# A change to a kernel

A Trainium2 kernel in Tile. Each change is traced through the code before it is run; then its result is given, and at the end why.

## The inputs

From the reference program:

~~~python
D_MODEL = 1024
BATCH = 1
SEQ = 512
DEPTH = 1
GRID_W = 64
NA_HEADS = 8
NA_HEAD_DIM = 64
NA_WIDTH = NA_HEADS * NA_HEAD_DIM
NA_WIN_ROWS_MAX = 8
NA_WIN_COLS = 16
MLA_HEADS = 8
MLA_Q_LORA = 256
MLA_KV_LORA = 128
MLA_NOPE_DIM = 64
MLA_ROPE_DIM = 32
MLA_QK_DIM = MLA_NOPE_DIM + MLA_ROPE_DIM
MLA_V_DIM = 64
MLA_WIDTH = MLA_HEADS * MLA_V_DIM
MLA_Q_BLOCK = 128
ROPE_THETA = 10000.0
IN_SIZES = (NA_WIDTH, NA_WIDTH, NA_WIDTH, MLA_Q_LORA, MLA_KV_LORA, MLA_ROPE_DIM, D_MODEL, D_MODEL)
IN_TOTAL = 3 * NA_WIDTH + MLA_Q_LORA + MLA_KV_LORA + MLA_ROPE_DIM + 2 * D_MODEL
FFN_HIDDEN = -(-8 * D_MODEL // (3 * 256)) * 256
DN_ALPHA = (2.0 * DEPTH) ** 0.25
DN_BETA = (8.0 * DEPTH) ** -0.25
LN_EPS = 1e-5
RMS_EPS = 1e-6
kernel_name = "hybrid_na2d_mla_gated_deepnorm_encoder"
_first_inputs = setup_inputs
_narrow_inputs = setup_inputs
~~~

The reference program's inputs, by name, type and shape:

~~~text
x: float32 [1, 512, 1024]
w_in: float32 [1, 1024, 4000]
b_gate: float32 [1, 2048]
na_rpb: float32 [1, 8, 15, 31]
mla_q_norm: float32 [1, 256]
mla_w_uq: float32 [1, 256, 768]
mla_kv_norm: float32 [1, 128]
mla_w_ukv: float32 [1, 128, 1024]
w_branch_na: float32 [1, 512, 1024]
w_branch_mla: float32 [1, 512, 1024]
w_out: float32 [1, 1024, 1024]
ln1_g: float32 [1, 1024]
ln1_b: float32 [1, 1024]
w_ffn_in: float32 [1, 1024, 5632]
w_ffn_out: float32 [1, 2816, 1024]
ln2_g: float32 [1, 1024]
ln2_b: float32 [1, 1024]
~~~

## The kernel

This version passes the check below.

~~~python
from contextlib import ExitStack
import concourse.bass as bass
import concourse.tile as tile
from concourse import mybir
from concourse._compat import with_exitstack
from concourse.masks import make_identity
F32 = mybir.dt.float32
F32R = mybir.dt.float32r
BF16 = mybir.dt.bfloat16
AF = mybir.ActivationFunctionType
ALU = mybir.AluOpType
AX = mybir.AxisListType
PSUM = bass.MemoryType.PSUM
P = 128
D = 1024
T = 512
KC = D // P
NTB = T // P
H = 8
HD = 64
QK = 96
LAT = 416
FF = 2816
NJ = FF // P
GRID_W = 64
ROWS = T // GRID_W
WIN_C = 16
ALPHA = 2.0 ** 0.25
LN_EPS = 1e-5
RMS_EPS = 1e-6
NA_SCALE = HD ** -0.5
MLA_SCALE = QK ** -0.5
MASKED = -1.0e30
WARM = 8
MLA_STEPS = (4, 1)
NA_STEPS = (4, 4, 4)
@with_exitstack
def encoder_block(
    ctx: ExitStack,
    tc: tile.TileContext,
    xT, xr, wlat, wv, wqk, wgb, wga, bgate, nabias, rope, gcols,
    wuq, wukv, wbr_b, wbr_a, wout, ln1, wfi, wfo, ln2, out,
):
    nc = tc.nc
    act, dve, pool, pe = nc.scalar, nc.vector, nc.gpsimd, nc.tensor
    cst = ctx.enter_context(tc.tile_pool(name="cst", bufs=1))
    sb = ctx.enter_context(tc.tile_pool(name="sb", bufs=1))
    ps = ctx.enter_context(tc.tile_pool(name="ps", bufs=1, space=PSUM))
    serial = [0]
    BUFS = dict(raw=2, hi=4, lo=4, X=8, QK=12, V=6, PT=10, SP=6, OT=10, G=8, M=3, Q=4, B=2, s=24, t=3)
    PBUFS = dict(A=3, S=2, T=2, V=1)
    def st(tag, shape, dt=F32):
        serial[0] += 1
        return sb.tile(shape, dt, tag=tag, name=f"{tag}{serial[0]}", bufs=BUFS[tag])
    def pt(tag):
        serial[0] += 1
        return ps.tile([P, 512], F32, tag="ps" + tag, name=f"ps{tag}{serial[0]}", bufs=PBUFS[tag])
    def f(ap):
        return ap.bitcast(F32)
    def split(raw, hi, lo):
        act.activation(hi, raw, AF.Copy)
        dve.tensor_tensor(out=lo, in0=raw, in1=f(hi), op=ALU.subtract)
    class Weights:
        def __init__(self, src, cols=D, step=512, tags=("raw", "hi", "lo")):
            raw = st(tags[0], [P, cols])
            nc.sync.dma_start(out=raw, in_=src)
            self.step, self.parts = step, []
            for c in range(0, cols, step):
                hi = st(tags[1], [P, step], F32R)
                lo = st(tags[2], [P, step], F32R)
                split(raw[:, c:c + step], hi, lo)
                self.parts.append((hi, lo))
        def __call__(self, c0, n):
            hi, lo = self.parts[c0 // self.step]
            c0 %= self.step
            return hi[:, c0:c0 + n], lo[:, c0:c0 + n]
    def mm3(o, a, b, first, last):
        (ah, al), (bh, bl) = a, b
        pe.matmul(o, lhsT=ah, rhs=bh, start=first, stop=False)
        pe.matmul(o, lhsT=ah, rhs=bl, start=False, stop=False)
        pe.matmul(o, lhsT=al, rhs=bh, start=False, stop=last)
    zeros = st("M", [P, 512], BF16)
    dve.memset(zeros, 0.0)
    idle = pt("T")
    for i in range(WARM):
        pe.matmul(idle, lhsT=zeros[:, :P], rhs=zeros, start=True, stop=True)
    ident = cst.tile([P, P], F32, name="ident")
    make_identity(nc, ident)
    half_neg = cst.tile([P, 1], F32, name="half_neg")
    pool.memset(half_neg, -0.5)
    inv_n = cst.tile([P, 2], F32, name="inv_n")
    pool.memset(inv_n[:, 0:1], 1.0 / 256)
    pool.memset(inv_n[:, 1:2], 1.0 / 128)
    def rsqrt_eps(src, eps, n=1):
        v = st("s", [P, n])
        pool.tensor_scalar(out=v, in0=src, scalar1=1.0, scalar2=eps, op0=ALU.mult, op1=ALU.add)
        o = st("s", [P, n])
        pool.tensor_tensor(out=o, in0=v, in1=half_neg.broadcast_to([P, n]), op=ALU.pow)
        return o
    xs = []
    latp = [pt(t) for t in ("A", "A", "A", "V")]
    for c in range(KC // 2):
        xraw = st("V", [P, 2, T])
        wraw = st("raw", [P, 2, LAT])
        if c == 0:
            for k in range(2):
                nc.sync.dma_start(out=wraw[:, k, :], in_=wlat[c][:, k, :])
                for t_ in (slice(0, 256), slice(256, 512)) if k == 0 else (slice(0, 512),):
                    nc.sync.dma_start(out=xraw[:, k, t_], in_=xT[c][:, k, t_])
        else:
            nc.sync.dma_start(out=xraw, in_=xT[c])
            nc.sync.dma_start(out=wraw, in_=wlat[c])
        xh = st("X", [P, 2, T], F32R)
        xl = st("X", [P, 2, T], F32R)
        xs.append((xh, xl))
        for k in range(2):
            wh = st("hi", [P, LAT], F32R)
            wl = st("lo", [P, LAT], F32R)
            split(wraw[:, k, :], wh, wl)
            for t_ in (slice(0, 256), slice(256, 512)) if c == 0 and k == 0 else (slice(0, 512),):
                split(xraw[:, k, t_], xh[:, k, t_], xl[:, k, t_])
            for tb in range(NTB):
                t_ = slice(tb * P, tb * P + P)
                mm3(latp[tb][:, :LAT], (xh[:, k, t_], xl[:, k, t_]), (wh, wl),
                    c == 0 and k == 0, c == KC // 2 - 1 and k == 1)
    def xk(kc, t_=slice(0, T)):
        h_, l_ = xs[kc // 2]
        return h_[:, kc % 2, t_], l_[:, kc % 2, t_]
    rope_sb = cst.tile([P, 2, NTB, 16], F32, name="rope_sb")
    nc.sync.dma_start(out=rope_sb, in_=rope)
    gc = cst.tile([P, 3], F32, name="gc")
    nc.sync.dma_start(out=gc, in_=gcols)
    bg = cst.tile([P, 16], F32, name="bg")
    nc.sync.dma_start(out=bg, in_=bgate)
    bgh = cst.tile([P, 16], F32, name="bgh")
    pool.tensor_scalar(out=bgh, in0=bg, scalar1=0.5, scalar2=0.0, op0=ALU.mult, op1=ALU.add)
    def evac_split(psv, hi, lo, scale=1.0):
        act.activation(hi, psv, AF.Copy if isinstance(scale, float) else AF.Identity, scale=scale)
        dve.scalar_tensor_tensor(out=lo, in0=psv, scalar=scale, in1=f(hi), op0=ALU.mult, op1=ALU.subtract)
    def transposed(tag, width, src):
        o = pt(tag)
        for tb in range(NTB):
            pe.transpose(o[:width, tb * P:tb * P + P], src(tb), ident)
        return o
    def evac_v(o, v):
        pv = o.rearrange("p (g b d) -> p g b d", g=4, b=2)
        vv = v.rearrange("p (g b d) -> p g b d", g=4, b=4)
        act.activation(vv[:, :, 0::3, :], pv, AF.Copy)
        dve.tensor_tensor(out=vv[:, :, 1:3, :], in0=pv, in1=f(vv[:, :, 0::3, :]), op=ALU.subtract)
    def values(vs, tag, stat, nk, mov):
        for tp in range(2):
            o = pt(tag)
            for i in range(2):
                tb = tp * 2 + i
                for kc in range(nk):
                    mm3(o[:, i * 256:i * 256 + 256], stat(kc, slice(tb * P, tb * P + P)), mov(kc),
                        kc == 0, kc == nk - 1)
                    if kc % 2 == 1:
                        yield
            v = st("V", [P, 1024], F32R)
            evac_v(o, v)
            vs.append(v)
    def vstat(vs, kc, hh):
        return vs[kc // 2][:, (kc % 2) * 512 + hh * P:(kc % 2) * 512 + hh * P + P]
    def values_na(half, tag):
        ws = [Weights(wv[half, i]) for i in range(2)]
        yield from values(vna[half], tag, xk, KC, lambda kc: ws[kc // 4]((kc % 4) * 256, 256))
    def values_mla(half):
        vmla[half] = []
        for _ in values(vmla[half], "A", lambda kc, t_: (ckv[0][:, t_], ckv[1][:, t_]), 1,
                        lambda kc: (uv[0][:, half * 256:half * 256 + 256], uv[1][:, half * 256:half * 256 + 256])):
            pass
    def proj_x(src, o):
        w = Weights(src)
        for kc in range(KC):
            mm3(o, w(kc * P, P), xk(kc), kc == 0, kc == KC - 1)
            yield
    gates = []
    ga = {}
    def gate_b(fc):
        o = pt("A")
        yield from proj_x(wgb[fc], o)
        g = st("G", [P, T])
        act.activation(g, o, AF.Tanh, bias=bgh[:, 8 + fc:9 + fc], scale=0.5)
        gates.append(g)
    def gate_a(fc, tag):
        o = pt("A")
        yield from proj_x(wga[fc], o)
        g = st(tag, [P, T])
        act.activation(g, o, AF.Tanh, bias=bgh[:, fc:fc + 1], scale=0.5)
        ga[fc] = g
    def branch(w, fc, ot, o):
        for kc in range(4):
            mm3(o, w(kc * 256 + (fc % 2) * P, P), ot[kc], kc == 0, kc == 3)
            yield
    def branch_b(pair):
        w = Weights(wbr_b[pair])
        for fc in (2 * pair, 2 * pair + 1):
            o = pt("A")
            yield from branch(w, fc, oB, o)
            dve.scalar_tensor_tensor(out=gates[fc], in0=gates[fc], scalar=1.0, in1=o, op0=ALU.add, op1=ALU.mult)
    filler = []
    def pump(n):
        while n > 0 and filler:
            try:
                next(filler[0])
                n -= 1
            except StopIteration:
                filler.pop(0)
    def drain(gen):
        while any(g is gen for g in filler):
            pump(1)
    vna = [[], []]
    filler.append(values_na(0, "S"))
    pump(2)
    uqw = [Weights(wuq[c], 768, 384, ("Q", "PT", "PT")) for c in range(2)]
    ukv_raw = st("Q", [P, 512])
    nc.sync.dma_start(out=ukv_raw, in_=wukv[:, 0:512])
    uk = (cst.tile([P, 512], F32R, name="ukh"), cst.tile([P, 512], F32R, name="ukl"))
    split(ukv_raw, *uk)
    ukv_raw = st("Q", [P, 512])
    nc.sync.dma_start(out=ukv_raw, in_=wukv[:, 512:1024])
    uv = (st("B", [P, 512], F32R), st("B", [P, 512], F32R))
    split(ukv_raw, *uv)
    kr = cst.tile([P, NTB, 32], F32, name="kr")
    latn = []
    for tb in range(NTB):
        ss = st("s", [P, 2])
        junk = st("M", [P, 384])
        act.activation(junk[:, :256], latp[tb][:, 0:256], AF.Square, accum_out=ss[:, 0:1])
        act.activation(junk[:, 256:384], latp[tb][:, 256:384], AF.Square, accum_out=ss[:, 1:2])
        act.activation(kr[:, tb, :], latp[tb][:, 384:416], AF.Copy)
        ms = st("s", [P, 2])
        pool.tensor_tensor(out=ms, in0=ss, in1=inv_n, op=ALU.mult)
        rs = rsqrt_eps(ms, RMS_EPS, 2)
        ln = st("SP", [P, 384])
        dve.tensor_scalar(out=ln[:, 0:256], in0=latp[tb][:, 0:256], scalar1=rs[:, 0:1], scalar2=None, op0=ALU.mult)
        dve.tensor_scalar(out=ln[:, 256:384], in0=latp[tb][:, 256:384], scalar1=rs[:, 1:2], scalar2=None, op0=ALU.mult)
        latn.append(ln)
    kro = cst.tile([P, NTB, 32], F32, name="kro")
    cos, sin = rope_sb[:, 0], rope_sb[:, 1]
    kt = [cst.tile([P, NTB, 16], F32, name=f"kt{i}") for i in range(4)]
    pool.tensor_tensor(out=kt[0], in0=kr[:, :, 0:16], in1=cos, op=ALU.mult)
    pool.tensor_tensor(out=kt[1], in0=kr[:, :, 16:32], in1=sin, op=ALU.mult)
    pool.tensor_tensor(out=kro[:, :, 0:16], in0=kt[0], in1=kt[1], op=ALU.subtract)
    pool.tensor_tensor(out=kt[2], in0=kr[:, :, 16:32], in1=cos, op=ALU.mult)
    pool.tensor_tensor(out=kt[3], in0=kr[:, :, 0:16], in1=sin, op=ALU.mult)
    pool.tensor_tensor(out=kro[:, :, 16:32], in0=kt[2], in1=kt[3], op=ALU.add)
    pump(100)
    filler.append(gate_b(0))
    latT = []
    for c in range(3):
        o = transposed("T", P, lambda tb: latn[tb][:, c * P:c * P + P])
        hi = st("OT", [P, T], F32R)
        lo = st("OT", [P, T], F32R)
        evac_split(o, hi, lo, gc[:, c:c + 1])
        latT.append((hi, lo))
    ckv = latT[2]
    pump(4)
    q_sb = []
    for tb in range(NTB):
        t_ = slice(tb * P, tb * P + P)
        banks = []
        for half in range(2):
            o = pt("A")
            for c in range(2):
                mm3(o[:, :384], (latT[c][0][:, t_], latT[c][1][:, t_]), uqw[c](half * 384, 384), c == 0, c == 1)
            banks.append(o)
        q = st("Q", [P, H, QK])
        act.activation(q[:, 0:6, 0:64], banks[0][:, :384].rearrange("p (h d) -> p h d", h=6), AF.Copy)
        act.activation(q[:, 6:8, 0:64], banks[1][:, :128].rearrange("p (h d) -> p h d", h=2), AF.Copy)
        h0 = banks[1][:, 128:256].rearrange("p (h d) -> p h d", h=H)
        h1 = banks[1][:, 256:384].rearrange("p (h d) -> p h d", h=H)
        cb = rope_sb[:, 0, tb:tb + 1, :].broadcast_to([P, H, 16])
        sbb = rope_sb[:, 1, tb:tb + 1, :].broadcast_to([P, H, 16])
        tmp = st("M", [P, 4, H, 16])
        dve.tensor_tensor(out=tmp[:, 0], in0=h0, in1=cb, op=ALU.mult)
        dve.tensor_tensor(out=tmp[:, 1], in0=h1, in1=sbb, op=ALU.mult)
        dve.tensor_tensor(out=tmp[:, 2], in0=h1, in1=cb, op=ALU.mult)
        dve.tensor_tensor(out=tmp[:, 3], in0=h0, in1=sbb, op=ALU.mult)
        pool.tensor_tensor(out=q[:, :, 64:80], in0=tmp[:, 0], in1=tmp[:, 1], op=ALU.subtract)
        pool.tensor_tensor(out=q[:, :, 80:96], in0=tmp[:, 2], in1=tmp[:, 3], op=ALU.add)
        q_sb.append(q)
    krT = transposed("T", 32, lambda tb: kro[:, tb, :])
    ksets = []
    for i in range(4):
        kh = st("QK", [QK, T], F32R)
        kl = st("QK", [QK, T], F32R)
        if i == 0:
            evac_split(krT[:32, :], kh[64:96, :], kl[64:96, :])
        else:
            act.activation(kh[64:96, :], krT[:32, :], AF.Copy)
            act.activation(kl[64:96, :], f(ksets[0][1][64:96, :]), AF.Copy)
        ksets.append((kh, kl))
    opairs = {}
    def finish_pv(o, name, h, outs):
        if h % 2 == 0:
            opairs[name] = st("M", [P, T])
        opair = opairs[name]
        main = slice(0, 64) if h % 2 == 0 else slice(64, 128)
        rest = slice(64, 128) if h % 2 == 0 else slice(0, 64)
        tmp = st("M", [P, T])
        act.activation(tmp[main, :], o[rest, :], AF.Copy)
        dve.tensor_tensor(out=opair[main, :], in0=o[main, :], in1=tmp[main, :], op=ALU.add)
        if h % 2 == 1:
            hi = st("OT", [P, T], F32R)
            lo = st("OT", [P, T], F32R)
            split(opair, hi, lo)
            outs.append((hi, lo))
    oB = []
    vmla = {}
    qts = {}
    accs = {}
    def mla_keys(pair):
        o = pt("A")
        c_ = slice(pair * P, pair * P + P)
        mm3(o, (uk[0][:, c_], uk[1][:, c_]), ckv, True, True)
        for e in range(2):
            kh, kl = ksets[(2 * pair + e) % 4]
            evac_split(o[e * 64:e * 64 + 64, :], kh[0:64, :], kl[0:64, :])
    def mla_queries(h):
        qT = transposed("T", QK, lambda tb: q_sb[tb][:, h, :])
        qh = st("QK", [QK, T], F32R)
        ql = st("QK", [QK, T], F32R)
        evac_split(qT[:QK, :], qh, ql, MLA_SCALE)
        qts[h] = (qh, ql)
    def mla_scores(h, half):
        kh, kl = ksets[h % 4]
        qh, ql = qts[h]
        probs = []
        for qb in (2 * half, 2 * half + 1):
            t_ = slice(qb * P, qb * P + P)
            s = pt("S")
            mm3(s, (qh[:, t_], ql[:, t_]), (kh, kl), True, True)
            mx = st("s", [P, 1])
            dve.reduce_max(out=mx, in_=s, axis=AX.X, negate=True)
            pr = st("SP", [P, 640])
            sm = st("s", [P, 1])
            act.activation(pr[:, :512], s, AF.Exp, bias=mx, accum_out=sm)
            rc = st("s", [P, 1])
            dve.reciprocal(out=rc, in_=sm)
            pool.tensor_scalar(out=pr[:, :512], in0=pr[:, :512], scalar1=rc, scalar2=0.0, op0=ALU.mult, op1=ALU.add)
            probs.append(pr)
        return probs
    def mla_apply(h, half, probs, steps):
        pts = []
        for kp in range(2):
            o = pt("T")
            for k in range(2):
                for qb in range(2):
                    kc = 2 * kp + k
                    pe.transpose(o[:, k * 256 + qb * P:k * 256 + qb * P + P], probs[qb][:, kc * P:kc * P + P], ident)
            ph = st("PT", [P, T], F32R)
            pl = st("PT", [P, T], F32R)
            evac_split(o, ph, pl)
            pts.append((ph, pl))
        pump(steps[0])
        if half == 0:
            accs[h] = pt("V")
        o = accs[h][:, half * 256:half * 256 + 256]
        for kc in range(NTB):
            v = vstat(vmla[h // 4], kc, h % 4)
            c_ = slice((kc % 2) * 256, (kc % 2) * 256 + 256)
            pe.matmul(o, lhsT=v, rhs=pts[kc // 2][0][:, c_], start=kc == 0, stop=False)
            pe.matmul(o, lhsT=v, rhs=pts[kc // 2][1][:, c_], start=False, stop=kc == NTB - 1)
        if half == 1:
            finish_pv(accs[h], "B", h, oB)
        pump(steps[1])
    oA = []
    qk = {}
    def na_qk(p):
        qo = pt("A")
        yield from proj_x(wqk[2 * p], qo)
        ko = pt("A")
        yield from proj_x(wqk[2 * p + 1], ko)
        for e in range(2):
            m_ = slice(e * 64, e * 64 + 64)
            r_ = slice(64 - e * 64, 128 - e * 64)
            q = st("QK", [P, T], F32R)
            act.activation(q[m_, :], qo[m_, :], AF.Copy, scale=NA_SCALE)
            dve.scalar_tensor_tensor(out=q[r_, :], in0=qo[m_, :], scalar=NA_SCALE, in1=f(q[m_, :]),
                                     op0=ALU.mult, op1=ALU.subtract)
            kh = st("QK", [P, T], F32R)
            act.activation(kh[m_, :], ko[m_, :], AF.Copy)
            act.activation(kh[r_, :], ko[m_, :], AF.Copy)
            kl = st("QK", [P, T], F32R)
            dve.tensor_tensor(out=kl[m_, :], in0=ko[m_, :], in1=f(kh[m_, :]), op=ALU.subtract)
            act.activation(kl[r_, :], f(kl[m_, :]), AF.Copy)
            qk[2 * p + e] = (q, kh, kl)
    def na_scores(h):
        q, kh, kl = qk[h]
        bias = st("B", [P, 3, 256])
        nc.sync.dma_start(out=bias, in_=nabias[h])
        probs = []
        for half in range(2):
            s = pt("S")
            for i in range(2):
                b = half * 2 + i
                k0 = (0, 64, 192, 256)[b]
                t_ = slice(b * P, b * P + P)
                so = s[:, i * 256:i * 256 + 256]
                pe.matmul(so, lhsT=q[:, t_], rhs=kh[:, k0:k0 + 256], start=True, stop=False)
                pe.matmul(so, lhsT=q[:, t_], rhs=kl[:, k0:k0 + 256], start=False, stop=True)
            pr = st("SP", [P, 640])
            z0, z1 = ((256, 576), (0, 320))[half]
            pool.memset(pr[:, z0:z0 + 64], 0.0)
            pool.memset(pr[:, z1:z1 + 64], 0.0)
            pv = pr.rearrange("p (a b) -> p a b", a=2)[:, :, half * 64:half * 64 + 256]
            dve.tensor_tensor(out=pv, in0=s.rearrange("p (a b) -> p a b", a=2),
                              in1=bias[:, half:half + 2, :], op=ALU.add)
            mx = st("s", [P, 2])
            dve.reduce_max(out=mx, in_=pv, axis=AX.X, negate=True)
            sm = st("s", [P, 2])
            for i in range(2):
                act.activation(pv[:, i, :], pv[:, i, :], AF.Exp, bias=mx[:, i:i + 1], accum_out=sm[:, i:i + 1])
            rc = st("s", [P, 2])
            dve.reciprocal(out=rc, in_=sm)
            for i in range(2):
                pool.tensor_scalar(out=pv[:, i, :], in0=pv[:, i, :], scalar1=rc[:, i:i + 1], scalar2=0.0,
                                   op0=ALU.mult, op1=ALU.add)
            probs.append(pr)
        return probs
    def na_apply(h, probs, steps):
        o = pt("T")
        pe.transpose(o[:, 0:128], probs[0][:, 0:128], ident)
        pe.transpose(o[:, 128:256], probs[0][:, 256:384], ident)
        pe.transpose(o[:, 256:384], probs[1][:, 256:384], ident)
        pe.transpose(o[:, 384:512], probs[1][:, 512:640], ident)
        oh = st("PT", [P, T], F32R)
        ol = st("PT", [P, T], F32R)
        evac_split(o, oh, ol)
        pump(steps[2])
        ih = st("PT", [P, T], F32R)
        il = st("PT", [P, T], F32R)
        for n, srcs in enumerate((
            (probs[0][:, 128:256], probs[0][:, 384:512], probs[1][:, 0:128]),
            (probs[0][:, 512:640], probs[1][:, 128:256], probs[1][:, 384:512]),
        )):
            o = pt("T")
            for i, src in enumerate(srcs):
                pe.transpose(o[:, i * P:i * P + P], src, ident)
            evac_split(o[:, 64:320], ih[:, n * 256:n * 256 + 256], il[:, n * 256:n * 256 + 256])
        pump(steps[0])
        o = pt("V")
        plan = [(0, oh, ol, 0, 0), (3, oh, ol, 256, 256), (1, ih, il, 0, 64), (2, ih, il, 256, 192)]
        for n, (c, a, b, c0, q0) in enumerate(plan):
            v = vstat(vna[h // 4], c, h % 4)
            pe.matmul(o[:, q0:q0 + 256], lhsT=v, rhs=a[:, c0:c0 + 256], start=n == 0, stop=False,
                      skip_group_check=True)
            pe.matmul(o[:, q0:q0 + 256], lhsT=v, rhs=b[:, c0:c0 + 256], start=False, stop=n == 3,
                      skip_group_check=True)
        finish_pv(o, "A", h, oA)
        pump(steps[1])
    values_mla(0)
    mla_keys(0)
    mla_queries(0)
    pump(8)
    filler.extend(gate_b(fc) for fc in range(1, KC))
    qk_gens = [na_qk(p) for p in range(4)]
    filler.append(qk_gens[0])
    pending = None
    for h in range(H):
        if h + 1 < H:
            if h % 2 == 1:
                mla_keys((h + 1) // 2)
            mla_queries(h + 1)
        if h == 3:
            values_mla(1)
        for half in range(2):
            probs = mla_scores(h, half)
            if pending:
                mla_apply(*pending, MLA_STEPS)
            pending = (h, half, probs)
    drain(qk_gens[0])
    filler.append(qk_gens[1])
    last = pending
    v1 = values_na(1, "A")
    pending = None
    for h in range(H):
        if h % 2 == 0:
            drain(qk_gens[h // 2])
        if h == 4:
            drain(v1)
        probs = na_scores(h)
        if last:
            mla_apply(*last, (2, 2))
            last = None
            filler.extend((branch_b(0), branch_b(1), qk_gens[2], v1, branch_b(2), qk_gens[3], branch_b(3)))
            filler.extend(gate_a(fc, "Q") for fc in range(4))
        if pending:
            na_apply(*pending, NA_STEPS)
        pending = (h, probs)
    na_apply(*pending, NA_STEPS)
    pump(1000)
    merged = []
    for fc in range(KC):
        if fc not in ga:
            filler.append(gate_a(fc, "M"))
            pump(100)
        g = ga[fc]
        if fc % 2 == 0:
            w = Weights(wbr_a[fc // 2])
        o = pt("A")
        for _ in branch(w, fc, oA, o):
            pass
        dve.scalar_tensor_tensor(out=g, in0=g, scalar=1.0, in1=o, op0=ALU.add, op1=ALU.mult)
        dve.tensor_tensor(out=g, in0=g, in1=gates[fc], op=ALU.add)
        mh = st("QK", [P, T], F32R)
        ml = st("PT", [P, T], F32R)
        split(g, mh, ml)
        merged.append((mh, ml))
    ACC = ("S", "S", "T", "T", "A", "A", "A", "V")
    def project_out(lhs, n, src, tail, early, tag, apart):
        held = {}
        def load(k):
            return held.pop(k) if k in held else Weights(src[k])
        acc = [[pt(ACC[tb * 2 + hf]) for hf in range(2)] for tb in range(NTB)]
        def step(k, w, tb, o, c0, width, first, last):
            t_ = slice(tb * P, tb * P + P)
            mm3(o, (lhs[k][0][:, t_], lhs[k][1][:, t_]), w(c0, width), first, last)
        for k in range(n - tail):
            w = load(k)
            if k > 0 and early:
                held[early[0]] = Weights(src[early[0]], D, D, ("raw", tag, tag))
                early = early[1:]
            for tb in range(NTB):
                for hf in range(2):
                    step(k, w, tb, acc[tb][hf], hf * 512, 512, k == 0, False)
        ws = [load(k) for k in range(n - tail, n)]
        for tb in range(NTB):
            if apart and tb == NTB - 1:
                extra = pt("S")
                pieces = [(acc[tb][0], 0, 512), (acc[tb][1], 512, 512), (extra[:, :256], 768, 256)]
                widths = (512, 256, 256)
            else:
                pieces = [(acc[tb][0], 0, 512), (acc[tb][1], 512, 512)]
                widths = (512, 512)
            for (o, c0, _), width in zip(pieces, widths):
                for k in range(tail):
                    step(n - tail + k, ws[k], tb, o[:, :width], c0, width, k == 0 and c0 == 768, k == tail - 1)
            yield tb, pieces
    def rows(src, tag):
        r = []
        for i in range(4):
            t = st(tag[i], [P, 512])
            nc.gpsimd.dma_start(out=t, in_=src[i].partition_broadcast(P))
            r.append(t)
        return r[0:2], r[2:4]
    def residual_norm(pieces, r, scale, g, b, done=None):
        for o, c0, width in pieces[:2]:
            dve.scalar_tensor_tensor(out=r[c0 // 512], in0=o, scalar=scale, in1=r[c0 // 512],
                                     op0=ALU.mult, op1=ALU.add)
        cuts = [(0, 512), (512, 512)] if len(pieces) == 2 else [(0, 256), (256, 256), (512, 256), (768, 256)]
        stt = st("t", [P, 6 * len(cuts)])
        for i, (c0, width) in enumerate(cuts):
            rv = r[c0 // 512][:, c0 % 512:c0 % 512 + width]
            if c0 == 768:
                dve.scalar_tensor_tensor(out=rv, in0=pieces[2][0], scalar=scale, in1=rv, op0=ALU.mult, op1=ALU.add)
            dve.bn_stats(out=stt[:, 6 * i:6 * i + 6], in_=rv)
        mv = st("s", [P, 2])
        dve.bn_aggr(out=mv, in_=stt.rearrange("p (n s) -> p n s", s=6))
        rs = rsqrt_eps(mv[:, 1:2], LN_EPS)
        for hf in range(2):
            dve.scalar_tensor_tensor(out=r[hf], in0=r[hf], scalar=mv[:, 0:1], in1=g[hf],
                                     op0=ALU.subtract, op1=ALU.mult)
        for c0, width in [(0, 512), (512, 512)] if len(pieces) == 2 else [(0, 512), (512, 256), (768, 256)]:
            hf, c_ = c0 // 512, slice(c0 % 512, c0 % 512 + width)
            dve.scalar_tensor_tensor(out=r[hf][:, c_], in0=r[hf][:, c_], scalar=rs, in1=b[hf][:, c_],
                                     op0=ALU.mult, op1=ALU.add)
            if done:
                done(c0, width, r[hf][:, c_])
    xres = []
    for tb in range(NTB):
        pair = []
        for hf in range(2):
            t = st("OT", [P, 512])
            nc.gpsimd.dma_start(out=t, in_=xr[tb][:, hf * 512:hf * 512 + 512])
            pool.tensor_scalar(out=t, in0=t, scalar1=ALPHA, scalar2=0.0, op0=ALU.mult, op1=ALU.add)
            pair.append(t)
        xres.append(pair)
    g1, b1 = rows(ln1, ("SP",) * 4)
    x1 = []
    x1T = []
    for tb, pieces in project_out(merged, KC, wout, 4, (4, 5, 6), "V", False):
        r = xres[tb]
        residual_norm(pieces, r, 0.5, g1, b1)
        x1.append(r)
        if tb % 2 == 1:
            u_ = slice((tb - 1) * P, (tb + 1) * P)
            for c in range(KC // 2):
                o = pt(("S", "T")[c % 2])
                for k in range(2):
                    fc = 2 * c + k
                    for i in range(2):
                        pe.transpose(o[:, k * 256 + i * P:k * 256 + i * P + P],
                                     x1[tb - 1 + i][fc // 4][:, (fc % 4) * P:(fc % 4) * P + P], ident)
                if tb == 1:
                    hi = st("X", [P, 2, T], F32R)
                    lo = st("X", [P, 2, T], F32R)
                    x1T.append((hi, lo))
                hi, lo = x1T[c]
                ov = o.rearrange("p (k t) -> p k t", k=2)
                act.activation(hi[:, :, u_], ov, AF.Copy)
                dve.tensor_tensor(out=lo[:, :, u_], in0=ov, in1=f(hi[:, :, u_]), op=ALU.subtract)
    for tb in range(NTB):
        for hf in range(2):
            pool.tensor_scalar(out=x1[tb][hf], in0=x1[tb][hf], scalar1=ALPHA, scalar2=0.0,
                               op0=ALU.mult, op1=ALU.add)
    HT = ["G"] * 8 + ["PT"] * 10 + ["QK"] * 12 + ["V2"] * 4 + ["Q"] * 4 + ["SP"] * 2
    SPLIT_FIRST = 1
    def h_slot(j):
        if 13 <= j < 17:
            t = st("V", [P, 2, T], F32R)
            return t[:, 0, :], t[:, 1, :]
        tag = "G" if j < 2 else "PT" if j < 7 else "QK" if j < 13 else "Q" if j < 19 else "G" if j < 21 else "SP"
        return st(tag, [P, T], F32R), st(tag, [P, T], F32R)
    hT = []
    for j in range(NJ):
        ws = [Weights(wfi[2 * j + i]) for i in range(2)]
        os = [pt("A"), pt("A")]
        for u_ in ((slice(0, 256), slice(256, 512)) if j < SPLIT_FIRST else (slice(0, 512),)):
            for o, w in zip(os, ws):
                for kc in range(KC):
                    mm3(o[:, u_], w(kc * P, P),
                        (x1T[kc // 2][0][:, kc % 2, u_], x1T[kc // 2][1][:, kc % 2, u_]), kc == 0, kc == KC - 1)
        sg = st("M", [P, T])
        act.activation(sg, os[0], AF.Silu)
        dve.tensor_tensor(out=sg, in0=sg, in1=os[1], op=ALU.mult)
        hi, lo = h_slot(j)
        split(sg, hi, lo)
        hT.append((hi, lo))
    g2, b2 = rows(ln2, ("OT", "OT", "B", "B"))
    for tb, pieces in project_out(hT, NJ, wfo, 6, (16, 17, 18, 19), "X", True):
        residual_norm(pieces, x1[tb], 1.0, g2, b2,
                      lambda c0, width, y: nc.sync.dma_start(out=out[tb * P:tb * P + P, c0:c0 + width], in_=y))
_INS = ["xT", "xr", "wlat", "wv", "wqk", "wgb", "wga", "bgate", "nabias", "rope", "gcols",
        "wuq", "wukv", "wbr_b", "wbr_a", "wout", "ln1", "wfi", "wfo", "ln2"]
_OUTS = [((T, D), "float32")]
def _layout(inputs):
    import numpy as np
    tok = np.arange(T).reshape(ROWS, GRID_W // 8, 8).transpose(1, 0, 2).reshape(-1)
    x = inputs["x"][0][tok]
    d = {}
    d["xT"] = x.T.reshape(KC // 2, 2, P, T).transpose(0, 2, 1, 3)
    d["xr"] = x.reshape(NTB, P, D)
    w = inputs["w_in"][0]
    def packed(m, cols):
        k, n = m.shape
        return m.reshape(k // P, P, n // cols, cols).transpose(2, 1, 0, 3).reshape(n // cols, P, k // P * cols)
    pe_order = np.concatenate([np.arange(0, 8), np.arange(16, 24), np.arange(8, 16), np.arange(24, 32)])
    latcols = np.concatenate([np.arange(1536, 1920), 1920 + pe_order])
    d["wlat"] = w[:, latcols].reshape(KC // 2, 2, P, LAT).transpose(0, 2, 1, 3)
    v = w[:, 1024:1536].reshape(2, 4, P, 2, 256)
    d["wv"] = v.transpose(3, 0, 2, 1, 4).reshape(2, 2, P, 1024)
    qk = w[:, 0:1024].reshape(D, 2, 4, P).transpose(0, 2, 1, 3).reshape(D, 1024)
    d["wqk"] = packed(qk, P)
    d["wga"] = packed(w[:, 1952:2976], P)
    d["wgb"] = packed(w[:, 2976:4000], P)
    d["bgate"] = inputs["b_gate"][0].reshape(16, P).T
    d["gcols"] = np.concatenate([inputs["mla_q_norm"][0].reshape(2, P), inputs["mla_kv_norm"][0].reshape(1, P)]).T
    uq = inputs["mla_w_uq"][0].reshape(256, H, QK)
    rot = uq[:, :, 64 + pe_order].reshape(256, H, 2, 16).transpose(0, 2, 1, 3).reshape(256, 256)
    d["wuq"] = np.concatenate([uq[:, :, :64].reshape(256, 512), rot], axis=1).reshape(2, P, 768)
    ukv = inputs["mla_w_ukv"][0].reshape(P, H, 2, 64)
    d["wukv"] = ukv.transpose(0, 2, 1, 3).reshape(P, 1024)
    d["wbr_a"] = packed(inputs["w_branch_na"][0], 256)
    d["wbr_b"] = packed(inputs["w_branch_mla"][0], 256)
    d["wout"] = inputs["w_out"][0].reshape(KC, P, D)
    fi = inputs["w_ffn_in"][0].reshape(D, 2, NJ, P).transpose(0, 2, 1, 3).reshape(D, 2 * FF)
    d["wfi"] = packed(fi, P)
    d["wfo"] = inputs["w_ffn_out"][0].reshape(NJ, P, D)
    d["ln1"] = np.stack([inputs["ln1_g"][0], inputs["ln1_b"][0]]).reshape(4, 512)
    d["ln2"] = np.stack([inputs["ln2_g"][0], inputs["ln2_b"][0]]).reshape(4, 512)
    r, c = tok // GRID_W, tok % GRID_W
    freq = np.float32(10000.0) ** (-np.arange(0, 16, 2, dtype=np.float32) / np.float32(16))
    ang = np.concatenate([r[:, None].astype(np.float32) * freq, c[:, None].astype(np.float32) * freq], axis=1)
    tab = np.stack([np.cos(ang), np.sin(ang)]).astype(np.float32)
    d["rope"] = tab.reshape(2, NTB, P, 16).transpose(2, 0, 1, 3)
    rpb = inputs["na_rpb"][0]
    parts = []
    for b, k0 in ((0, 0), (1, 64), (3, 256)):
        q, k = np.arange(b * P, b * P + P)[:, None], np.arange(k0, k0 + 256)[None, :]
        start = np.clip(c[q] - WIN_C // 2, 0, GRID_W - WIN_C)
        inside = (c[k] >= start) & (c[k] < start + WIN_C)
        dr = r[k] - r[q] + 7
        dc = np.where(inside, c[k] - c[q] + WIN_C - 1, 0)
        parts.append(np.where(inside, rpb[:, dr, dc], np.float32(MASKED)))
    d["nabias"] = np.stack(parts, axis=2)
    return d, tok
def kernel(**inputs):
    import numpy as _np
    import concourse.bacc as _bacc
    import concourse.tile as _tile
    from concourse import mybir as _mybir
    from concourse.bass_utils import run_bass_kernel_spmd as _run
    data, tok = _layout({k: _np.asarray(v) for k, v in inputs.items()})
    nc = _bacc.Bacc("TRN2", target_bir_lowering=False, num_devices=1)
    arrays, args = {}, []
    for name in _INS:
        a = _np.ascontiguousarray(data[name])
        arrays[f"in_{name}_dram"] = a
        args.append(nc.dram_tensor(f"in_{name}_dram", a.shape, _mybir.dt.from_np(a.dtype), kind="ExternalInput").ap())
    for i, (shape, dtype) in enumerate(_OUTS):
        dt = _mybir.dt.from_np(_np.dtype(dtype))
        args.append(nc.dram_tensor(f"out_{i}_dram", shape, dt, kind="ExternalOutput").ap())
    with _tile.TileContext(nc) as tc:
        encoder_block(tc, *args)
    r = _run(nc, [arrays], core_ids=[0])
    got = r.results[0]["out_0_dram"]
    y = _np.empty_like(got)
    y[tok] = got
    return y[None]
~~~

## The check

Each version is built for the chip and then run in the instruction-level simulator with its race detector on. The run must end, and the outputs must be finite and agree with the reference within bounds. A version can fail by a data race, a semaphore race, a deadlock, NaN or inf, wrong values, a read of memory that it has not written, or a refusal by the build. The simulator fills memory that was never written with NaN and refuses most reads of bytes that still belong to an earlier tile. Tile gives a tile its slot at its first write; tiles of one tag take their slots in the order in which the code first writes them, while other ready work may be reordered; a deadlock over slots is found when the kernel is built. The race detector takes semaphore waits and drains, with what follows from them, as order. Queue order serves between TensorE's matmuls and transposes, except in the row-tile case below; on another engine it does not order a compute instruction's write after an earlier compute instruction's read, whatever the distance. It also counts as data races, when nothing orders them, two engines on one PSUM bank and 32-partition quadrant, reads included; two matmuls from different row tiles of one tiling mode into one bank and quadrant; and two Pool instructions in which different Q7 cores both read or both write the same 16 partitions, the cores being counted from each operand's start partition. A wait on an engine's compute instruction covers its earlier compute instructions. Most reads of SBUF or PSUM bytes last written under another tensor's name are refused, padding included.

## Change 1, to the kernel above

~~~diff
--- before.py
+++ after.py
@@ -48,7 +48,7 @@
     ps = ctx.enter_context(tc.tile_pool(name="ps", bufs=1, space=PSUM))
     serial = [0]
     BUFS = dict(raw=2, hi=4, lo=4, X=8, QK=12, V=6, PT=10, SP=6, OT=10, G=8, M=3, Q=4, B=2, s=24, t=3)
-    PBUFS = dict(A=3, S=2, T=2, V=1)
+    PBUFS = dict(A=3, S=1, T=3, V=1)
     def st(tag, shape, dt=F32):
         serial[0] += 1
         return sb.tile(shape, dt, tag=tag, name=f"{tag}{serial[0]}", bufs=BUFS[tag])
~~~

### Trace

1. The diff has one hunk.
   - `PBUFS = dict(A=3, S=2, T=2, V=1)` becomes `dict(A=3, S=1, T=3, V=1)`.
   - It touches PSUM tags `psS` (two slots to one) and `psT` (two slots to three). No shape, index or operand changes.

2. Space. `pt` makes `[P, 512]` F32 tiles, 2 KiB per partition, one bank each. The new total is 3+1+3+1 = 8 banks, and the Trainium skill's PSUM page gives 8 banks of 2 KiB per partition. The total is unchanged, so there is no space refusal.

3. The extra T slot. T users are `idle`, `transposed("T", ...)`, `mla_apply`, `na_apply`, the x1 transposes and two entries of `ACC`. No line needs T to have only two slots, so more slots only loosen waits. This closes.

4. Early users of S: does any hold two S tiles at once?
   - `values_na(0, "S")` goes through `values`: for tp = 0 it fills `o` through i = 0, 1 and kc = 0..7, then `evac_v(o, v)` reads it. The tp = 1 tile is first written after that. One live tile suffices.
   - The `pump(2)` after appending it suspends the generator partway through the tp = 0 tile. No other S tile is made before `pump(100)` finishes the generator, because `uqw`, `split` and the latent norm loop use no S. This closes.

5. Attention. In `mla_scores`, `s = pt("S")` is written by `mm3`, then read by `reduce_max` and `act.activation(pr[:, :512], s, AF.Exp...)`. The next qb's S waits only for those reads, which depend on `mx`, `sm` and an SP slot, never on the next S. In `na_scores`, `s` is read by one `dve.tensor_tensor` into `pv`, and the second half's S waits for that read. With one slot these lose overlap but make no cycle. `values_na(1, "A")` uses A.

6. `project_out` is the place where S tiles are held. `ACC = ("S", "S", "T", "T", "A", "A", "A", "V")` and `acc = [[pt(ACC[tb * 2 + hf]) for hf in range(2)] for tb in range(NTB)]`. So acc[0][0] and acc[0][1] are both S, acc[1] is T,T, acc[2] is A,A, and acc[3] is A,V. All eight are accumulated across the k loop. The demand is S=2, T=2, A=3, V=1, which is the old table; the new table offers S=1.

7. First trips with `merged`, n = 8, tail = 4. At k = 0, tb = 0, hf = 0, the matmuls with start true take the only S slot for acc[0][0]. At hf = 1 the first matmul writes acc[0][1], needing that same slot. The slot is released only after every access of acc[0][0], including its k = 1, 2, 3 matmuls, its tail matmuls for k = 4..7, and the first `dve.scalar_tensor_tensor` of `residual_norm`.

8. Could other ready work finish acc[0][0] while acc[0][1] waits? Suppose the scheduler passes over the stalled matmul.
   - `Weights` takes two `hi` and two `lo` tiles per k at step 512, and `hi=4, lo=4`.
   - k = 0 holds slots 0 and 1, k = 1 slots 2 and 3. The k = 2 first part reuses the slot of k = 0 part 0, which is free once all four acc[tb][0] have used it.
   - The k = 2 second part needs the slot of k = 0 part 1. That part is read by the k = 0 matmuls of acc[0][1], which are stalled. So it is never freed.
   - Tiles of one tag are first written in code order, so k = 3 and k = 7 parts queue behind it. Weights 4, 5 and 6 sit in V through `held`, but `ws = [load(k) for k in range(n - tail, n)]` loads k = 7 through hi/lo.

9. The acc[0][0] tail matmuls include k = 7 (`stop` at `k == tail - 1`), so they cannot run, the `residual_norm` read cannot run, and the S slot stays held. The chain closes: acc[0][1] waits on the release of acc[0][0], that waits on k = 7's weights, those wait on k = 0 part 1, and that waits on acc[0][1]. Without reordering the cycle is shorter, since later PE work stands behind the stalled matmul.

10. Remaining places. The second `project_out` call (`hT`, n = 22) repeats the demand and would also stall. The `extra = pt("S")` and the x1 transposes come after this first stall. The third T slot cannot help, as tag `psS` has its own slots.

11. Weighing. The slot cycle is certain on every schedule and is met while the build allocates slots, before any simulated access could race or give wrong values. The forecast is a deadlock over the S slot, in the first `project_out`, found when the kernel is built.

Verdict before the run: it deadlocks (chance of passing: 2 in 100).

### Result

The version deadlocked.

~~~text
DeadlockException: Deadlock detected!
Tile psS900_3683 (needed by I-3703, InstMatmult from kernel.py::79) is waiting for a slot of tag 'psS' of pool 'ps' (bufs=1); all of that tag's slots are held by psS899_3682.
Tile raw978_4092 (needed by I-4093, InstDMACopy from kernel.py::66) is waiting for a slot of tag 'raw' of pool 'sb' (bufs=2); all of that tag's slots are held by raw936_3844, raw973_4082.
Tile hi937_3846 (needed by I-3848, InstActivation from kernel.py::61) is waiting for a slot of tag 'hi' of pool 'sb' (bufs=4); all of that tag's slots are held by hi910_3696, hi915_3730, hi923_3770, hi931_3810.
If the tiles on a line above must be live at the same time, raise bufs= for their tag or give some of them another tag.
  line 706, in kernel: with _tile.TileContext(nc) as tc:
~~~

## Trying a fix

Steps 6, 7 and 9 found it: psS899 is acc[0][0], psS900 is acc[0][1], with one S slot. hi937, the first part of k = 7, waits on the second parts hi910, hi915, hi923 and hi931. ACC must ask for S=1, T=3.

~~~diff
--- before.py
+++ after.py
@@ -510,5 +510,5 @@
         split(g, mh, ml)
         merged.append((mh, ml))
-    ACC = ("S", "S", "T", "T", "A", "A", "A", "V")
+    ACC = ("S", "T", "T", "T", "A", "A", "A", "V")
     def project_out(lhs, n, src, tail, early, tag, apart):
         held = {}
~~~

ACC then holds one S, three T, three A and one V, exactly the eight slots of PBUFS, in both project_out calls. The x1 transposes begin after the reads of acc[0] and acc[1], so S and T slots come free, and extra takes the S slot after the tb = 0 norm. Every other S user holds one tile at a time, and four live SP tiles fit in six. The remaining risk is a slot wait not seen here; it looks small. Chance of passing: 93 in 100.

The patched version passed the check.

The pass confirms that one S, three T, three A and one V accumulator fit the new `PBUFS` in both `project_out` calls; the patched version was not run on a chip. The patch cures the fault and keeps the whole change. The single S slot, which is the change's own choice, makes the first write of each score tile in `mla_scores` and `na_scores` wait for the last read of the one before.

## Why change 1 failed

The rule is Tile's slot rule, stated in part in the check and borne out by the message: a tile's first write waits until its tag has a free slot, and a slot frees only after the holder's last access. `pt` takes slots by tag, so a spare T slot cannot serve an S tile. Before the change, `S=2, T=2` matched the two S and two T entries of `ACC`.

On a chip. The build stops while the instructions are being ordered, so no program exists and nothing reaches a chip.

The trace in hindsight. Steps 6, 7 and 9 decided it: S demand two against one slot, and a release that needs k = 7.

Step 8 has false details. "The k = 2 second part needs the slot of k = 0 part 1": hi923, that very part, holds a slot. "k = 3 and k = 7 parts queue behind it": hi931, the second part of k = 3, holds one too; the first blocked `hi` tile is hi937 of k = 7. The slip is to tie each k = 2 part to one slot of k = 0: the first part of k = 1 frees a slot as well, and a freed slot serves the tag's next tile. The jam is four second halves. Step 9 repeats the slip in "those wait on k = 0 part 1": hi937 waits for any one of the four, and k = 0's is only one of them.

The result settles step 8's question whether reordering could rescue `acc[0][0]`. Step 10's second stall was never reached; in the patched version both calls use the new `ACC`, which lacks that shortage. Its pass also bears out steps 3 to 5: the other users of S and T build and run with one S slot and three T slots.

To carry over. When a change takes slots from a tag, even where the pool's total stays the same, count the tiles of that tag that stay live together, as in the `ACC` list. Where they exceed its slots, check whether releasing the first tile needs work that itself waits, through data, order or other slots, for the blocked tile.
